# A change to a kernel

A Trainium2 kernel in Tile. Each change is traced through the code before it is run; then its result is given, and at the end why.

## The inputs

From the reference program:

~~~python
D_MODEL = 2048
BATCH = 1
SEQ = 512
DEPTH = 1
DEC_BATCH = 8
DEC_SEQ = 4
PAST_LEN = 1024
PAGE_SIZE = 128
HEAD_DIM = 128
N_HEADS = D_MODEL // HEAD_DIM
NSA_HEADS = N_HEADS // 2
FOX_HEADS = N_HEADS - NSA_HEADS
NSA_KV_HEADS = NSA_HEADS // 4
NSA_GROUP = NSA_HEADS // NSA_KV_HEADS
NSA_WIDTH = NSA_HEADS * HEAD_DIM
FOX_WIDTH = FOX_HEADS * HEAD_DIM
MIX_WIDTH = NSA_WIDTH + FOX_WIDTH
CMP_BLOCK = 32
SEL_BLOCK = 64
SEL_TOPK = 16
WINDOW = 512
Q_BLOCK = 128
FORCED_SCORE = 1e4
RMS_EPS = 1e-6
IN_SPLITS = (NSA_WIDTH, 6 * NSA_KV_HEADS * HEAD_DIM, 3 * NSA_HEADS, NSA_WIDTH,
             FOX_WIDTH, FOX_WIDTH, FOX_WIDTH, FOX_HEADS, FOX_WIDTH)
IN_COLS = sum(IN_SPLITS)
kernel_name = 'nsa_fox_parallel_heads_step'
_drawn_inputs = setup_inputs
def setup_inputs(seed: int = 0) -> dict:
    key = jax.random.key(seed)
    ks = jax.random.split(key, 16)
    f32 = jnp.float32
    n_pages = PAST_LEN // PAGE_SIZE
    n_used = DEC_BATCH * n_pages
    n_pool = (5 * n_used + 3) // 4
    w_buf = min(WINDOW, PAST_LEN)
    nrm = jax.random.normal
    x_prompt = nrm(ks[0], (BATCH, SEQ, D_MODEL), f32)
    x_sample = nrm(ks[1], (DEC_BATCH, DEC_SEQ, D_MODEL), f32)
    cache_nsa_kv = nrm(ks[2], (DEPTH, n_pool, PAGE_SIZE, 4, NSA_KV_HEADS, HEAD_DIM), f32)
    cache_fox_kv = nrm(ks[3], (DEPTH, n_pool, PAGE_SIZE, 2, FOX_HEADS, HEAD_DIM), f32)
    cache_fox_logf = jax.nn.log_sigmoid(2.0 + nrm(ks[4], (DEPTH, n_pool, PAGE_SIZE, FOX_HEADS), f32))
    state_nsa_win = nrm(ks[5], (DEPTH, DEC_BATCH, w_buf, 2, NSA_KV_HEADS, HEAD_DIM), f32)
    page_table = jax.random.permutation(ks[6], n_pool)[:n_used].reshape(DEC_BATCH, n_pages).astype(jnp.int32)
    norm_in = 1.0 + 0.01 * nrm(ks[7], (DEPTH, D_MODEL), f32)
    w_in = nrm(ks[8], (DEPTH, D_MODEL, IN_COLS), f32) * D_MODEL ** -0.5
    b_gate = 0.1 * nrm(ks[9], (DEPTH, 3 * NSA_HEADS), f32)
    b_forget = 2.0 + 0.1 * nrm(ks[10], (DEPTH, FOX_HEADS), f32)
    cmp_pe = 0.1 * nrm(ks[11], (DEPTH, 2, CMP_BLOCK, HEAD_DIM), f32)
    cmp_w = nrm(ks[12], (DEPTH, 2, CMP_BLOCK, HEAD_DIM, HEAD_DIM), f32) * (CMP_BLOCK * HEAD_DIM) ** -0.5
    w_out = nrm(ks[13], (DEPTH, MIX_WIDTH, D_MODEL), f32) * MIX_WIDTH ** -0.5
    norm_final = 1.0 + 0.01 * nrm(ks[14], (D_MODEL,), f32)
    return {'x_prompt': x_prompt, 'x_sample': x_sample, 'cache_nsa_kv': cache_nsa_kv,
            'cache_fox_kv': cache_fox_kv, 'cache_fox_logf': cache_fox_logf,
            'state_nsa_win': state_nsa_win, 'page_table': page_table,
            'norm_in': norm_in, 'w_in': w_in, 'b_gate': b_gate, 'b_forget': b_forget,
            'cmp_pe': cmp_pe, 'cmp_w': cmp_w, 'w_out': w_out, 'norm_final': norm_final}
def setup_inputs(seed=0):
    import zlib
    import numpy as np
    out = dict(_drawn_inputs(seed))
    spreads = {}
    factors = {'norm_in': 5.581, 'b_gate': 7.805, 'norm_final': 31.033, 'cmp_pe': 4.721}
    for name, (base, spread) in spreads.items():
        noise = np.random.default_rng([zlib.crc32(name.encode()), seed]).standard_normal(out[name].shape)
        drawn = base * np.exp(spread * noise) if base else spread * noise
        out[name] = __import__('jax').numpy.asarray(drawn.astype(out[name].dtype))
    for name, factor in factors.items():
        out[name] = (out[name] * factor).astype(out[name].dtype)
    return out
~~~

## The kernel

This version passes the check below. Parts that the changes do not touch are left out, as marked.

~~~python
from contextlib import ExitStack, contextmanager
import concourse.bass as bass
import concourse.tile as tile
from concourse import mybir
from concourse._compat import with_exitstack
F32 = mybir.dt.float32
F32R = mybir.dt.float32r
I32 = mybir.dt.int32
AF = mybir.ActivationFunctionType
OP = mybir.AluOpType
AX = mybir.AxisListType
P = 128
NEG = -1e30
SCALE = 128.0 ** -0.5
D = 2048
KT = 16
SEQ = 512
NB = 8
NT = 4
TOK = 544
# ... lines 21 to 31 left out
class Clock:
    HOP = 0.25
    def __init__(self):
        self.t = dict(pe=0.0, dve=0.0, act=0.0, pool=0.0, sp=0.0)
        self.bus = self.ring = 0.0
        self.slot, self.wr, self.rd, self.plane, self.parts = {}, {}, {}, {}, {}
        self.end = 0.0
        self.stall = {}
        self.who = ""
    def key(self, ap):
        n = ap.tensor.name
        return (n, ap.offset // self.plane[n]) if n in self.plane else self.slot.get(n)
    def keys(self, ap):
        k, part = self.key(ap), self.parts.get(ap.tensor.name)
# ... lines 46 to 51 left out
    def ready(self, ap):
        return max(max(self.wr.get(k, (0.0, 0))[0], self.rd.get(k, (0.0, 0))[0]) for k in self.keys(ap)) + self.HOP
    def cost(self, eng, op, out, ins, accum):
        if eng == "pe":
# ... lines 56 to 64 left out
        if eng == "act":
            return 0.19 + 0.00081 * n + (0.19 if accum else 0.0)
        if eng == "dve" and op == "transpose":
            return 0.15 + n * 0.00105
        if eng == "dve":
# ... lines 70 to 72 left out
    def note(self, eng, op, a, k):
        aps = [x for x in a if isinstance(x, bass.AP)] + [k[n] for n in ("in_", "bias", "scale") if isinstance(k.get(n), bass.AP)]
        outs = []
        if "out" in k:
            outs.append(k["out"])
        else:
            outs.append(aps.pop(0))
        accum = k.get("accum_out")
        if accum is not None:
            outs.append(accum)
        start = self.t[eng]
        reads = [s for x in aps for s in self.keys(x)]
        writes = [s for x in outs for s in self.keys(x)]
        for s in reads:
            w = self.wr.get(s)
            if w:
                start = max(start, w[0] + (self.HOP if w[1] != eng else 0.0))
        for s in writes:
            for d in (self.wr, self.rd):
                w = d.get(s)
                if w and not ("dma" in op and w[1] == "dma"):
                    start = max(start, w[0] + (self.HOP if w[1] != eng else 0.0))
        dma = "dma" in op
        if eng == "pe" and start > self.t[eng] + 0.02:
            self.stall[self.who] = self.stall.get(self.who, 0.0) + start - self.t[eng]
        if dma:
            if eng == "pool":
                self.t[eng] = start = start + (1.04 if "indirect" in op else 0.75)
            else:
                self.ring = start = max(start, self.ring) + 0.47
                self.t[eng] += 0.06
            size = 4.0 * max(x.shape[0] * elems(x) for x in outs)
            self.bus = max(self.bus, start + 0.65) + size / 320e3
            end = self.bus + 1.0
            eng = "dma"
        else:
            end = start + self.cost(eng, op, outs[0], aps, accum is not None)
            self.t[eng] = end
            self.end = max(self.end, end + self.HOP)
        for s in reads:
            if s:
                self.rd[s] = max(self.rd.get(s, (0.0, 0)), (end, eng))
        for s in writes:
            if s:
                self.wr[s] = (end, eng)
class Engine:
    def __init__(self, clock, eng, name):
        self.clock, self.eng, self.name = clock, eng, name
    def __getattr__(self, op):
        fn = getattr(self.eng, op)
        def call(*a, **k):
            self.clock.note(self.name, op, a, k)
            return fn(*a, **k)
        return call
class Engines:
    def __init__(self, nc, clock):
        self.nc = nc
        for attr, name in (("tensor", "pe"), ("vector", "dve"), ("scalar", "act"), ("gpsimd", "pool"), ("sync", "sp")):
            setattr(self, attr, Engine(clock, getattr(nc, attr), name))
    def __getattr__(self, n):
        return getattr(self.nc, n)
class Tiles:
    def __init__(self, clock, pl, name):
        self.clock, self.pl, self.name, self.count = clock, pl, name, {}
    def tile(self, shape, dtype, name, tag=None, bufs=1):
        tag = tag or name
        t = self.pl.tile(shape, dtype, name=name, tag=tag, bufs=bufs)
        n = self.count.get(tag, 0)
        self.count[tag] = n + 1
        self.clock.slot[t.tensor.name] = (self.name, tag, n % bufs)
        return t
    def free_at(self, tag, bufs, ahead=0):
        k = (self.name, tag, (self.count.get(tag, 0) + ahead) % bufs)
        return max(self.clock.wr.get(k, (0.0, 0))[0], self.clock.rd.get(k, (0.0, 0))[0])
class Streams:
    AHEAD = 0.5
    def __init__(self, clock):
        self.clock = clock
        self.items = []
        self.flags = set()
        self.left = {"tr": 2, "nat": 2}
    def add(self, gen, front=False, filler=False):
# ... lines 155 to 157 left out
        else:
            self.items.append(s)
    def pump(self):
        c = self.clock
        moved = again = False
        while True:
            again = False
            for s in list(self.items):
# ... lines 166 to 172 left out
                c.end = now
                c.who = s["gen"].__name__
                try:
                    r = next(s["gen"])
                except StopIteration:
                    self.items.remove(s)
                    c.who = ""
                    continue
                c.who = ""
# ... lines 182 to 184 left out
                elif isinstance(r, tuple):
                    s["flags"] = r
                elif isinstance(r, list):
                    s["at"] = max(c.ready(x) for x in r)
                elif callable(r):
                    s["test"] = r
                elif not s["filler"]:
                    s["at"] = c.end
            if not again:
                return moved
    def take(self, n=1):
        yield lambda: self.left["tr"] >= n and all(self.psum.free_at("tr", 2, i) + 0.1 <= self.clock.t["pe"] for i in range(n))
# ... lines 197 to 204 left out
    def until(self, done):
        idle = 0
        while not done():
# ... lines 208 to 210 left out
            self.clock.t["pe"] += 0.1
            self.clock.stall["idle"] = self.clock.stall.get("idle", 0.0) + 0.1
# ... lines 213 to 222 left out
def trunk_step(ctx, tc, x_prompt, x_sample, cache_nsa_kv, cache_fox_kv, cache_fox_logf, state_nsa_win,
# ... lines 224 to 226 left out
    clock = Clock()
    nc = Engines(tc.nc, clock)
# ... lines 229 to 231 left out
    def tile_pool(name, **kw):
        with tc.tile_pool(name=name, bufs=1, **kw) as pl:
            yield Tiles(clock, pl, name)
# ... lines 235 to 240 left out
    S = Streams(clock)
    S.psum = psum
    flags = S.flags
    def scratch(name, shape):
        ap = nc.dram_tensor(name, shape, F32, kind="Internal").ap()
        clock.plane[ap.tensor.name] = elems(ap)
# ... lines 247 to 250 left out
    m_scr = scratch("scr_m", [16, P, TOK])
    z_scr = scratch("scr_z", [32, P, TOK])
# ... lines 253 to 260 left out
    def con_rows(*parts):
        rows = dict(t=[[0, 4], [0, 8], [1, 4]], h=[[0, 4], [1, 8], [0, 4]], b=[[1, 4], [0, 8], [0, 4]],
                    k=[[32, 4], [16, 2], [0, 4], [1, 4]], i8=[[1, 8]], i14=[[1, 14]], nb=[[1, 8], [0, 4]], nt=[[0, 8], [1, 4]],
                    n32=[[32, 32]], jj=[[1, SEQ]], rel=[[-P, 4], [32, 16]], sel=[[4, 4], [0, 8], [1, 4]])
        n = 0
        for part, names in zip(parts, (("t", "h", "b", "k"), ("i8", "i14", "nb", "nt", "n32", "rel", "sel"), ("jj",))):
            a = n
            for name in names:
# ... lines 269 to 271 left out
                iota(part[:, n - a:n - a + w], rows[name], dict(i14=1, rel=31).get(name, 0), 0)
# ... lines 273 to 282 left out
    def cp(out, in_, scale=1.0):
        nc.scalar.activation(out, in_, AF.Copy, scale=scale)
# ... lines 285 to 289 left out
    def split(*parts):
        for hi, lo, src, *sc in parts:
            cp(hi, src, *sc)
# ... lines 293 to 299 left out
    def mm(out, a, b, start=True, stop=True):
        nc.tensor.matmul(out, a, b, start=start, stop=stop, skip_group_check=True)
# ... lines 302 to 308 left out
    tri_le = cst.tile([P, P], F32, name="tri_le")
    nc.vector.tensor_scalar(tri_le, jp, 0.0, None, op0=OP.is_ge)
# ... lines 311 to 314 left out
    ones = cst.tile([P, P], F32, name="ones")
    nc.vector.memset(ones, 1.0)
    bias32 = cst.tile([P, 32], F32, name="bias32")
    w_0 = []
    h_hi = keep.tile([P, KT, TOK], F32R, name="h_hi")
    h_lo = keep.tile([P, KT, TOK], F32R, name="h_lo")
    def by_rows(t):
        clock.parts[t.tensor.name] = (KT * TOK, TOK)
        return t
    by_rows(h_hi), by_rows(h_lo)
# ... lines 325 to 327 left out
    lf_p = keep.tile([P, 4, 8], F32, name="lf_p")
# ... lines 329 to 331 left out
    rsb = keep.tile([P, TOK], F32, name="rsb")
    tiles = []
    raws, wsp, later = {}, {}, []
    W_RAW, W_AHEAD = 4, 2
    def w_dma(m):
# ... lines 337 to 339 left out
        spec = tiles[t]
        raws[m] = raw = wts.tile([P, 4, P], F32, name="raw", bufs=W_RAW)
        src = spec["w"]
        ld = src.shape[-1]
        c = spec.get("rows", (0, 1, 2, 3))[c]
        for (col, n, at) in spec["cols"]:
# ... lines 346 to 353 left out
    def w_split(m, part):
# ... lines 355 to 357 left out
        n = tiles[t]["m"]
        raw = raws[m][:, :, :n]
        if part == 0:
            wsp[m] = [wts.tile([P, 4, P], F32R, name=w, bufs=W_AHEAD + 1) for w in ("whi", "wlo")]
            cp(wsp[m][0][:, :, :n], raw)
        else:
            low(*(x[:, :, :n] for x in wsp[m]), raw)
            del raws[m]
            w_dma(m + W_RAW)
    def run_tiles(t0, t1):
        for t in range(t0, t1):
            spec = tiles[t]
            if t == 0:
                S.need("begun")
            if t - 2 >= 0:
                S.need(f"post{t - 2}")
            n = spec["m"]
# ... lines 375 to 380 stand in the diff
                m = t * 4 + c
                if t == 0:
                    S.need(*[f"x{c * 4 + kk}" for kk in range(4)])
                    for hf, cut in enumerate(cuts):
                        sl = slice(*cut)
                        for b in (h_hi, h_lo):
                            for kk in range(4):
                                mm(ps[hf][kk * 32:kk * 32 + 32], w_0[0][:, m * 4 + kk], b[:, c * 4 + kk, sl].bitcast(F32),
                                   c == 0 and b is h_hi, c == 3 and b is h_lo)
                            S.pump()
                    w_split(m + W_AHEAD, 0)
                    w_split(m + W_AHEAD, 1)
                    if c == 3:
                        for hf, cut in enumerate(cuts):
                            cp(zt[:, slice(*cut)], ps[hf])
                        flags.add("t0")
                    S.pump()
                    continue
                hi, lo = wsp.pop(m)
                if "rows" in spec:
                    S.need(*[f"h{spec['rows'][c] * 4 + kk}" for kk in range(4)])
                for hf, cut in enumerate(cuts):
                    sl = slice(*cut)
                    for kk in range(4):
                        k = spec.get("rows", (0, 1, 2, 3))[c] * 4 + kk
                        mm3(ps[hf][:n], (hi[:, kk, :n], lo[:, kk, :n]), (h_hi[:, k, sl], h_lo[:, k, sl]),
                            c == 0 and kk == 0, c == 3 and kk == 3)
# ... lines 408 to 424 stand in the diff
            S.pump()
    def store_natural(zt, dst_p, dst_s, keep_at=None):
        yield from S.take_nat()
        nat = stg.tile([P, TOK // 32, 32], F32, name="nat", bufs=2)
        yield [nat]
        nc.vector.transpose(nat.rearrange("p t f -> p (t f)"), zt)
        yield
        by_token = lambda ap, at, row, q: dram(ap, at + q * 32, [[row, 32], [32 * row, SEQ // 32], [1, 32]])
        for q in range(4):
            rows = nat[q * 32:q * 32 + 32]
            nc.sync.dma_start(by_token(*dst_p, q), rows[:, :SEQ // 32])
            if len(dst_s.ap) == 4:
                nc.sync.dma_start(dram(dst_s, q * 32, list(dst_s.ap)[1:]), rows[:, SEQ // 32])
            if keep_at is not None:
                nc.sync.dma_start(by_token(n_scr, keep_at * SEQ * P, P, q), rows[:, :SEQ // 32])
        if len(dst_s.ap) == 3:
            nc.sync.dma_start(dst_s, nat[:, SEQ // 32])
# ... lines 442 to 452 left out
    def post_qn(h):
        def f(zt):
            nc.sync.dma_start(z_scr[h], zt)
# ... lines 456 to 458 left out
    def post_nkv(slot, kvh):
        def f(zt):
            if slot in (2, 4):
                nc.sync.dma_start(z_scr[28 + (slot - 2) + kvh], zt)
            yield from store_natural(zt, *dst_nsa(slot, kvh), {0: 12 + kvh, 1: 14 + kvh, 3: 8 + kvh, 5: 10 + kvh}.get(slot))
            flags.add(f"nkv{slot}{kvh}")
        return f
    def post_qf(h):
        def f(zt):
            nc.sync.dma_start(z_scr[8 + h], zt)
            nc.vector.tensor_scalar(qs_f[:, h, :], zt[:, SEQ:TOK], SCALE, None, op0=OP.mult)
# ... lines 470 to 472 left out
    def post_kf(h):
        def f(zt):
            nc.sync.dma_start(z_scr[16 + h], zt)
            nc.vector.tensor_copy(ks_f[:, h, :], zt[:, SEQ:TOK])
            yield from store_natural(zt, *dst_fox(h, 0))
            flags.add(f"k{h}")
        return f
    def post_vf(h):
        def f(zt):
            yield from store_natural(zt, *dst_fox(h, 1), h)
            flags.add(f"v{h}")
        return f
    def post_gf(zt):
        yield from S.take()
        ps = tr_tile([P, 5, 32])
        for i in range(5):
            m = P if i < 4 else 32
            mm(ps[:m, i, :], zt[:, i * P:i * P + m], w_0[1])
        flags.add("post0")
        yield "rsb"
# ... lines 493 to 497 left out
        for i in range(5):
            m = P if i < 4 else 32
            nc.vector.scalar_tensor_tensor(z[:m, i, :], ps[:m, i, :], rs[:m, i:i + 1], bias32[:m], op0=OP.mult, op1=OP.add)
# ... lines 501 to 513 left out
        ef = e[:, :, 24:]
        u = t(gb, 120, 8)
        nc.vector.tensor_scalar(u, ef, 1.0, None, op0=OP.add)
        l = t(gb, 160, 8)
        nc.scalar.activation(l, u, AF.Ln)
        r = t(gb, 200, 8)
        nc.vector.tensor_scalar(r, u, 1.0, None, op0=OP.subtract)
        nc.vector.tensor_tensor(r, ef, r, op=OP.subtract)
        ru = t(gb, 240, 8)
        nc.vector.reciprocal(ru, u)
        nc.vector.tensor_tensor(r, r, ru, op=OP.mult)
        yield
        nc.vector.tensor_tensor(l, l, r, op=OP.add)
        nc.vector.tensor_scalar(a, zf, 0.0, None, op0=OP.min)
        nc.vector.tensor_tensor(lf_p, a[:, :4], l[:, :4], op=OP.subtract)
        nc.vector.tensor_tensor(lf_s, a[:32, 4], l[:32, 4], op=OP.subtract)
        yield
        nc.sync.dma_start(dram(fox_logf_prompt, 0, [[8, P], [8 * P, 4], [1, 8]]), lf_p)
# ... lines 532 to 540 stand in the diff
        yield from S.take()
        pt = tr_tile([8, 4, P])
        for i in range(4):
            nc.tensor.transpose(pt[:, i, :], dcum[:, i, :], ident)
        yield
        yield from S.take_nat()
        dt_ = stg.tile([P, TOK // 32, 32], F32, name="nat", bufs=2).rearrange("p t f -> p (t f)")[:8, :SEQ].rearrange("p (a b) -> p a b", a=4)
        nc.vector.tensor_copy(dt_, pt)
        S.put()
        yield
        nc.sync.dma_start(d_scr, dt_.rearrange("p a b -> p (a b)"))
        S.put_nat()
        flags.add("gf")
    def load(t, src):
        nc.sync.dma_start(t, src)
        return t
    def load_page(t, cache, i, rows):
        x = i // 8 % 2
# ... lines 559 to 571 left out
    def pair(pl, shape, name, bufs=1):
        return [pl.tile(shape, F32R, name=name + x, tag=name + x, bufs=bufs) for x in "hl"]
    def fox_prompt(pl, hh):
# ... lines 575 to 580 left out
        def apply():
            for h in heads:
# ... lines 583 to 587 left out
                for pr in range(2):
# ... lines 589 to 618 left out
                    cp(ot, acc)
# ... lines 620 to 623 left out
        for h in heads:
# ... lines 625 to 636 left out
            for pr in range(2):
# ... lines 638 to 640 left out
                for il in range(2):
# ... lines 642 to 646 left out
                    ps = tr_tile([P, SEQ])
                    mm3(ps[:, :nn], (q[0][:, i * P:n], q[1][:, i * P:n]), (k[0][:, :nn], k[1][:, :nn]), True, True)
                    p = pl.tile([P, 256 + 256 * pr], F32, name=f"fp{pr}", bufs=2)
                    pp.append(p)
# ... lines 651 to 653 left out
                    yield [ps, p]
                    nc.vector.tensor_tensor(p[:, i * P:n], p[:, i * P:n], cmask, op=OP.add)
                    st = pl.tile([P, 4], F32, name="fst", bufs=4)
                    ss.append(st)
                    nc.vector.tensor_tensor_reduce(p[:, :n], ps[:, :n], p[:, :n], 1.0, -3e38, OP.add, OP.max,
# ... lines 659 to 669 left out
                jobs.append(pp)
# ... lines 671 to 678 left out
    def fox_sample_setup():
        sm = fxk.tile([32, 6, 32], F32, name="sm")
        brow, same, incl, low, valid, fmask = (sm[:, i, :] for i in range(6))
# ... lines 682 to 690 left out
        nc.vector.tensor_scalar(same, brow, bcol, None, op0=OP.is_equal)
        nc.vector.tensor_tensor(incl, same, tri_le[:32, :32], op=OP.mult)
        nc.vector.tensor_tensor(low, same, tri_gt[:32, :32], op=OP.mult)
        nc.vector.tensor_scalar(valid, jp[:32, :32], 0.0, None, op0=OP.is_le)
        nc.vector.tensor_tensor(valid, valid, same, op=OP.mult)
        nc.vector.tensor_scalar(fmask, valid, 1e30, -1e30, op0=OP.mult, op1=OP.add)
        irep = fxk.tile([32, 4, 32], F32, name="irep")
        nc.vector.tensor_copy(irep, ident[:32, None, :32].to_broadcast([32, 4, 32]))
        FS.update(incl=incl, low=low, fmask=fmask, irep=irep.rearrange("p g a -> p (g a)"))
# ... lines 700 to 723 left out
        for x in range(4):
            rows = [t[:, x // 2, x % 2 * 4:x % 2 * 4 + 4].rearrange("p k a -> p (k a)") for t in (lg, cs)]
            mm(tq[:, x, :], rows[0], tri_gt, x == 0, False)
            mm(tq[:, x, :], rows[1], ones, False, x == 3)
        yield
        sf = fx.tile([P, 1040], F32, name="ft", bufs=2)[:, :512]
        cp(sf, tq.rearrange("p k j -> p (k j)"))
# ... lines 731 to 736 left out
    def fox_sample(hh):
        seq = [(0, bq, kq * 4 + k) for kq in range(2) for bq in range(2) for k in range(4)]
        seq += [(1, bq, kb) for bq in range(2) for kb in range(8)]
        pages, at = {}, [0, 0]
# ... lines 741 to 748 left out
                                  lambda c: c[0, :, 1, hs, :].rearrange("p h d -> p (h d)"))
                    else:
                        gather(pg[:, b], dram(cache_fox_kv, 0, [[512, n_pool * 512], [1, 512]]),
                               IX["f"][hh][:, bq * 8 + kb, b:b + 1])
                at[0] += 1
        qb = fx.tile([P, 4, 4, 64], F32, name="fqb")
        nc.vector.memset(qb, 0.0)
        yield ("fs_setup",)
        ahead()
        yield tuple(f"{n}{4 * hh + g}" for g in range(4) for n in "qk")
        s = fx.tile([P, 1056], F32, name="fss")
        load(s[:, :1024], dram(f_scr, hh * 32 * 1024, [[1024, 32], [0, 4], [1, 1024]]))
        for b in range(4):
            for db in range(4):
                nc.vector.tensor_copy(
                    qb[b * 32:b * 32 + 32, db].rearrange("p g (q c) -> p g q c", q=2)[:, :, :, b * 4:b * 4 + 4],
                    qs_f[db * 32:db * 32 + 32, hs].rearrange("p g (q c) -> p g q c", q=2)[:, :, :, b * 4:b * 4 + 4])
# ... lines 766 to 771 stand in the diff
        for g in range(4):
            q = slice(g * 32, g * 32 + 32)
            mm(tn[q, :32], qs_f[:, hh * 4 + g, :], ks_f[:, hh * 4 + g, :], False, False)
            mm(tn[q, :32], FS["incl"], lm[:, g, :], False, False)
            mm(tn[q, 32:33], FS["incl"], lf_s[:, hh * 4 + g:hh * 4 + g + 1], False, True)
        yield
        dcol = fx.tile([P, 1], F32, name="dcol", bufs=2)
        nc.vector.tensor_copy(s[:, 1024:], tn[:, :32])
        nc.vector.tensor_copy(dcol, tn[:, 32:33])
        S.put()
        def scores(acc, half, bq, kp, t):
            for c in range(2):
                db = half * 2 + c
                for g in range(4):
                    mm(acc[g * 32:g * 32 + 32, kp * 256:(kp + 1) * 256], qb[:, db, g, bq * 16:bq * 16 + 32],
                       t.rearrange("p k (a g c i) -> p g c k a i", a=4, g=4, c=2)[:, g, c], bq == 0 and db == 0, bq == 1 and db == 3)
        for kq in range(2):
            acc = psum.tile([P, SEQ], F32, name="accv", tag="accv", bufs=1)
# ... lines 790 to 804 left out
            sl = s[:, kq * 512:(kq + 1) * 512]
            nc.vector.scalar_tensor_tensor(sl, acc, dcol, sl, op0=OP.add, op1=OP.add)
# ... lines 807 to 819 left out
        for kq in range(2):
# ... lines 821 to 825 left out
            for k in range(4):
                o = (kq * 4 + k) * P
                (cp if k % 2 else nc.vector.tensor_copy)(turn(pt[:, o:o + P]), flat(tp[:, k, :]))
# ... lines 829 to 836 left out
        for bq in range(2):
# ... lines 838 to 841 left out
            for kb in range(8):
                pg = pages.pop(at[1])
                yield [pg, pt, acc]
                for b in range(4):
                    o = kb * P + (bq * 4 + b) * 16
                    mm(acc[b * 32:b * 32 + 32], pt[:, o:o + 32], pg[:, b], kb == 0, False)
# ... lines 848 to 850 left out
            for b in range(4):
                o = (bq * 4 + b) * 16
                mm(acc[b * 32:b * 32 + 32], pn[:, o:o + 32], vsn, False, True)
            yield
            cp(ob, acc)
# ... lines 856 to 867 left out
    def compress(pl):
# ... lines 869 to 891 left out
        for kv in range(2):
# ... lines 893 to 907 left out
            for v in range(2):
                sl = slice(v * 16, v * 16 + 16)
                yield from split((cb[0][:, :, sl], cb[1][:, :, sl], cq[:, :, sl]))
            ps, psc = s_tile([P, SEQ]), s_tile([34, P])
            def products(s, c, w, X):
                cc = s * 2 + c
                mm3(ps, (w[0][:, c, :], w[1][:, c, :]), (X[0][:, c, :], X[1][:, c, :]), cc == 0, cc == 31)
                mm3(psc, (cb[0][:, cc, :], cb[1][:, cc, :]), (w[0][:, c, :], w[1][:, c, :]), cc == 0, cc == 31)
            prev = None
            for s in range(17):
                if s < 16:
# ... lines 919 to 926 left out
                    for bh in range(2):
# ... lines 928 to 936 left out
                        parts.append((o[0], o[1], t.rearrange("p (a c i) -> p c a i", c=2, i=32)))
# ... lines 938 to 946 left out
            cp(pn, psc)
# ... lines 948 to 957 left out
            src = ps.rearrange("p (b v n) -> p v b n", b=8, v=2)
# ... lines 959 to 966 left out
            else:
# ... lines 968 to 977 left out
                cp(vn, tp)
                vq = pl.tile([16, 2, P], F32, name="vq")
                cp(vq, tq)
# ... lines 981 to 985 left out
    def nsa_prompt(pl):
# ... lines 987 to 999 left out
        def apply():
            for kvh in range(2):
# ... lines 1002 to 1010 left out
                for _ in range(8):
# ... lines 1012 to 1017 left out
                    for j in range(nj + 2):
# ... lines 1019 to 1029 left out
                        elif j == nj:
# ... lines 1031 to 1051 left out
                    cp(ot, acc.rearrange("p (g t) -> p g t", g=2))
# ... lines 1053 to 1057 left out
        for kvh in range(2):
# ... lines 1059 to 1064 left out
            for br in range(2):
                t = load(pl.tile([P, SEQ], F32, name="nz", bufs=2), z_scr[(28 if br == 0 else 30) + kvh][:, :SEQ])
                yield [t]
                sl = slice(br * P, (br + 1) * P)
                yield from split((K[0][:, :, sl], K[1][:, :, sl], t.rearrange("p (j k) -> p j k", k=P)))
            kb = kc[:, None, kvh * 16:kvh * 16 + 16].to_broadcast([P, 4, 16])
            yield from split((K[0][:, :, 256:272], K[1][:, :, 256:272], kb))
            for pr in range(2):
# ... lines 1073 to 1076 left out
                for g in range(2):
# ... lines 1078 to 1080 left out
                    bias.append(b)
# ... lines 1082 to 1084 left out
                    q.append(qq)
                yield
                for i in range(4):
# ... lines 1088 to 1101 left out
                    for g in range(2):
                        lhs = tuple(q[g][x][:, i * P:n] for x in range(2))
                        st = pl.tile([P, 8], F32, name="nst", bufs=4)
                        ss.append(st)
                        for c, (ja, jb) in enumerate(chunks):
                            ps = s_tile([P, SEQ])
                            yield [ps]
                            w = (jb - ja) * 256
                            end = c == len(chunks) - 1
                            if end and w == 256:
                                mm3(ps[:, :272], lhs, tuple(K[x][:, ja, :272] for x in range(2)), True, True)
                                sc_ = ps[:, 256:272]
                            else:
                                mm3(ps[:, :w], lhs, tuple(K[x][:, ja:jb, :256] for x in range(2)), True, True)
                            if end and w == 512:
# ... lines 1117 to 1120 left out
                            sv = ps[:, :w].rearrange("p (j r k) -> p r j k", r=2, k=P)
# ... lines 1122 to 1127 left out
                            if end:
# ... lines 1129 to 1139 left out
                    nc.vector.tensor_tensor(pc, pc, sc[:, 0:2, None].to_broadcast([P, 2, 16]), op=OP.subtract)
# ... lines 1141 to 1147 left out
                    nc.vector.tensor_tensor(pc, pc, sc[:, 2:4, None].to_broadcast([P, 2, 16]), op=OP.mult)
                    scale(1)
                    jobs.append((h0, i, pg, pc))
        yield "nsap"
    def nsa_sample(pl):
# ... lines 1153 to 1155 left out
        qz = load(T("qz", [P, 8, 32]), dram(z_scr, SEQ, [[TOK, P], [P * TOK, 8], [1, 32]]))
        ks = load(T("ks", [P, 4, 32]), dram(z_scr, 28 * P * TOK + SEQ, [[TOK, P], [P * TOK, 4], [1, 32]]))
# ... lines 1158 to 1169 left out
        def page_in():
            if pages:
# ... lines 1172 to 1174 left out
                got.append(t)
        def win_in():
            if wins:
                part, b, half = wins.pop()
                wgot.append(load(T("wk", [P, 2, 256], SWK), dram(
# ... lines 1180 to 1184 left out
        sel_v = con_load(T("sel_v", [32, P]), "sel")
# ... lines 1186 to 1214 left out
            nc.vector.tensor_scalar(sf[:, 1, :], r[:2, 0, :], -1.0, -1024.0 + 512 * x, op0=OP.mult, op1=OP.add)
            nc.vector.tensor_scalar(sf[:, 1, :], sf[:, 1, :], ab[:, 1:2], ab[:, 0:1], op0=OP.mult, op1=OP.add)
            nc.vector.tensor_tensor(srow[:, x, :], sf[:, 1, :], sf[:, 0, :], op=OP.mult)
        yield
        qv = T("qv", [P, 2, 4, 32])
        nc.scalar.activation(qv, jp[:, :1, None, None].to_broadcast([P, 2, 4, 32]), AF.Copy, scale=0.0)
        for _ in range(SWK - 1):
            win_in()
        yield
        for grp in range(2):
            kc = load(T("kvc", [P, 2, 256]), kc_scr)
            eqb = T("eqb", [P, 1], 2)
            nc.vector.tensor_scalar(eqb, bcol, float(4 * grp), None, op0=OP.add)
            for v in range(2):
                nc.vector.tensor_scalar(qv[:, v, :, v * 16:v * 16 + 16].rearrange("p b (g t) -> p b g t", t=4),
                                        qz[:, v * 4:v * 4 + 4, grp * 16:grp * 16 + 16].rearrange("p g (b t) -> p b g t", t=4),
                                        SCALE, None, op0=OP.mult)
# ... lines 1232 to 1237 stand in the diff
            gm, relc, rb = T("gm", [P, 3, 8]), T("relc", [P, 256]), T("rb", [P, 40])
            nc.vector.tensor_scalar(rb[:, :8], i8, eqb, NEG, op0=OP.not_equal, op1=OP.mult)
            nc.vector.tensor_scalar(rb[:, 8:], n32, float(31 - 1024), tcol, op0=OP.add, op1=OP.subtract)
            nc.vector.tensor_tensor(relc.rearrange("p (b n) -> p b n", b=8), rb[:, :8, None].to_broadcast([P, 8, 32]),
                                    rb[:, None, 8:].to_broadcast([P, 8, 32]), op=OP.add)
            reln, okn, ok2 = T("reln", [P, 32]), T("okn", [P, 32]), T("ok2", [P, 32])
            nc.vector.tensor_scalar(reln, nnb[:, 1, :], tcol, None, op0=OP.subtract)
            nc.vector.tensor_scalar(okn, nnb[:, 0, :], eqb, None, op0=OP.is_equal)
            nc.vector.scalar_tensor_tensor(ok2, reln, 0.0, okn, op0=OP.is_le, op1=OP.mult)
            nc.vector.tensor_tensor(reln, reln, ok2, op=OP.mult)
            nc.vector.tensor_scalar(ok2, ok2, 1e30, -1e30, op0=OP.mult, op1=OP.add)
            nc.vector.tensor_tensor(reln, reln, ok2, op=OP.add)
            yield
            nc.vector.tensor_tensor(gm, tg.rearrange("p (h r) -> p r h", r=3), hm[:, None, :].to_broadcast([P, 3, 8]), op=OP.mult)
            S.put()
            gr = T("gr", [P, 3], 2)
            nc.vector.tensor_reduce(gr, gm, axis=AX.X, op=OP.add)
            PT = T("PT", [P, 14, P])
            ps = s_tile([P, 256])
            yield [kc]
            for v in range(2):
                mm(ps, qall[v], kc[:, v, :], v == 0, v == 1)
            yield
            st, pcs = T("sst", [P, 16], 2), T("t2", [P, 256])
            nc.vector.scalar_tensor_tensor(pcs, relc, slope, ps, op0=OP.mult, op1=OP.add)
# ... lines 1263 to 1275 left out
            mm(tsc, G, scr)
# ... lines 1277 to 1288 left out
            for br in range(2):
                nk = 1024 if br == 0 else 512
                ps = [s_tile([P, SEQ]) for _ in range(nk // SEQ)]
                prev = None
                def scores_of(half, kt):
                    dst = ps[half // 2]
                    for v in range(2):
                        for bb in range(4):
                            mm(dst[bb * 32:bb * 32 + 32, (half % 2) * 256:(half % 2) * 256 + 256], qv[:, v, bb, :], kt[:, bb, v, :],
                               v == 0 and half % 2 == 0, False)
                    if half % 2:
                        mm(dst, srow[:, 1 if br else half // 2, :], jrow, False, True)
                yield list(ps)
                for half in range(nk // 256):
                    kt = pl.tile([P, 4, 2, 256], F32, name="skt", bufs=2)
                    for bb in range(4):
# ... lines 1305 to 1318 left out
                        (cp if bb % 2 else nc.vector.tensor_copy)(kt[:, bb], tp.rearrange("p v k d -> p v (k d)"))
# ... lines 1320 to 1326 left out
                for v in range(2):
                    mm(tn, qall[v], ks[:, br * 2 + v, :], v == 0, v == 1)
# ... lines 1329 to 1336 left out
                if br == 0:
                    for x in range(2):
                        nc.vector.tensor_tensor_reduce(p[:, x * SEQ:(x + 1) * SEQ].rearrange("p (k c) -> p k c", c=64),
                                                       ps[x].rearrange("p (k c) -> p k c", c=64),
                                                       mb[:, x * 8:x * 8 + 8, None].to_broadcast([P, 8, 64]), 1.0,
                                                       st[:, 5 + 3 * x:6 + 3 * x], OP.add, OP.max,
                                                       accum_out=st[:, 8 - 4 * x:9 - 4 * x])
                else:
                    nc.vector.tensor_tensor(p[:, :4], ps[0][:, :4], wmask, op=OP.add)
                    nc.vector.tensor_copy(p[:, 4:nk], ps[0][:, 4:nk])
# ... lines 1347 to 1359 left out
                for b0 in range(0, nk // P, 4):
# ... lines 1361 to 1365 left out
                    (cp if b0 == 0 else nc.vector.tensor_copy)(PT[:, 8 * br + b0:8 * br + b0 + 4], tp)
# ... lines 1367 to 1376 left out
            def values(k, srcs, n=P, first=False, last=False):
                for bb in range(4):
                    mm(acc[bb * 32:bb * 32 + 32], PT[:n, k, bb * 32:bb * 32 + 32], srcs[bb], first, last)
# ... lines 1380 to 1397 left out
            cp(orw, acc)
# ... lines 1399 to 1404 left out
            for v in range(2):
                nc.vector.tensor_copy(o_s[:, v * 4:v * 4 + 4, grp * 16:grp * 16 + 16].rearrange("p g (b t) -> p b g t", t=4),
                                      tp[:, v, :].rearrange("p (b h t) -> p b h t", b=4, h=8)[:, :, v * 4:v * 4 + 4, :])
            S.put()
        flags.add("nsas")
    MX = {}
    def post_z(hd):
        def f(zt):
            if "mx" in MX:
                nc.scalar.activation(MX["mx"][:, hd, :], zt, AF.Silu)
                MX["kept"].add(hd)
            else:
                nc.scalar.activation(zt, zt, AF.Silu)
                yield
                nc.sync.dma_start(m_scr[hd], zt)
            flags.add(f"z{hd}")
            yield
# ... lines 1422 to 1433 stand in the diff
    def turn_in(hd):
        yield (f"mix{hd}", "in_done")
        m = MX["mx"][:, hd, :]
        cp(h_hi[:, hd, :], m)
        low(h_hi[:, hd, :], h_lo[:, hd, :], m)
        flags.add(f"h{hd}")
    def post_y(n, r0=0, r1=4, smp=True):
        nr = r1 - r0
        got = []
        def ahead():
            if fin and not got:
                got.append(load(fin.tile([P, 4, P], F32, name="xr", bufs=2)[:, :nr],
                                dram(x_prompt, r0 * P * D + n * P, [[D, P], [D * P, nr], [1, P]])))
                if smp:
                    got.append(load(fin.tile([32, P], F32, name="xs", bufs=2), dram(x_sample, n * P, [[D, 32], [1, P]])))
        def f(zt):
            yield "fin"
            ahead()
            xr, xs = got[0], got[-1]
            sl = slice(n * P, (n + 1) * P)
            yield from S.take(2)
            psn = tr_tile([P, 4, P])[:, :nr]
            for i in range(nr):
                nc.tensor.transpose(psn[:, i, :], zt[:, (r0 + i) * P:(r0 + i + 1) * P], ident)
            if smp:
                pss = tr_tile([32, P])
                nc.tensor.transpose(pss, zt[:, SEQ:TOK], ident)
            yield
            nc.vector.tensor_tensor(res[:, r0:r1, sl], psn, xr, op=OP.add)
            if smp:
                nc.vector.tensor_tensor(res[:32, 4, sl], pss, xs, op=OP.add)
            S.put(2)
            yield
            for i in [*range(r0, r1)] + [4] * smp:
                m = P if i < 4 else 32
                jk = fin.tile([P, P], F32, name="fjk", bufs=2)
                nc.scalar.activation(jk[:m], res[:m, i, sl], AF.Square, accum_out=ssq[:m, i, n:n + 1])
            yield
            nc.vector.tensor_tensor(res[:, r0:r1, sl], res[:, r0:r1, sl], nfb[:, None, sl].to_broadcast([P, nr, P]), op=OP.mult)
            if smp:
                nc.vector.tensor_tensor(res[:32, 4, sl], res[:32, 4, sl], nfb[:32, sl], op=OP.mult)
        f.ahead = ahead
        return f
    def finish(r0, r1, smp, last):
        yield tuple(f"post{t}" for t in range(n_in, last + 1))
# ... lines 1479 to 1484 left out
        for i in range(a, b):
            m = P if i < 4 else 32
            for q in range(2):
                sl = slice(q * 1024, (q + 1) * 1024)
                if q == 0:
                    nc.vector.tensor_scalar(res[:m, i, sl], res[:m, i, sl], rso[:m, i - a:i - a + 1], None, op0=OP.mult)
                else:
                    nc.scalar.activation(res[:m, i, sl], res[:m, i, sl], AF.Copy, scale=rso[:m, i - a:i - a + 1])
                for x in range(2 * q, 2 * q + 2):
                    later.append((y_prompt if i < 4 else y_sample, (i * P * D if i < 4 else 0) + x * 512, m, i, x))
# ... lines 1495 to 1499 left out
        dst, at, m, i, x = later.pop(0)
# ... lines 1501 to 1510 left out
    def add_tile(w, cols, post):
        tiles.append({"w": w, "cols": cols, "m": sum(c[1] for c in cols), "post": post})
    def add_in(col, post):
        add_tile(w_in2, [(col, P, 0)], post)
# ... lines 1515 to 1523 left out
    n_in = len(tiles)
    for n in range(KT - N_TWO):
        add_tile(w_out2, [(n * P, P, 0)], post_y(n))
    for rows, cut in (((2, 4, True), (256, TOK)), ((0, 2, False), (0, 256))):
# ... lines 1528 to 1531 left out
    for t in range(n_in, len(tiles)):
        tiles[t]["rows"] = (0, 1, 2, 3)
    def start():
        with tile_pool("pre") as pre:
# ... lines 1536 to 1538 left out
            clock.parts[xt.tensor.name] = (4 * D, D)
# ... lines 1540 to 1547 left out
            clock.parts[ss.tensor.name] = (5, 1)
# ... lines 1549 to 1561 left out
            nc.vector.tensor_tensor(hs, ts, gT[:, :, None].to_broadcast([P, KT, 32]), op=OP.mult)
            cp(h_hi[:, :, SEQ:], hs)
# ... lines 1564 to 1575 left out
                nc.vector.scalar_tensor_tensor(h_lo[:, k, :SEQ], tp, g, h_hi[:, k, :SEQ], op0=OP.mult, op1=OP.subtract)
                flags.add(f"x{k}")
                if k == 3:
                    flags.add("begun")
            yield "t0"
            for i in range(4):
                if i != 1:
                    nc.scalar.activation(jk("a"), xt[:, :, i, :], AF.Square, accum_out=ss[:, i:i + 1])
                else:
                    nc.vector.tensor_tensor_reduce(jk("d"), xt[:, :, i, :], xt[:, :, i, :], 1.0, 0.0, OP.mult, OP.add,
                                                   accum_out=ss[:, i:i + 1])
            yield [ss]
            rstd_of(ss, 5, rs, tmp)
            yield
            dg = pre.tile([P, 5, P], F32, name="dg")
            for i in range(5):
                m = P if i < 4 else 32
# ... lines 1593 to 1600 stand in the diff
            flags.add("rsb")
        flags.add("started")
    IX = {}
    def index_tiles():
        ptb = big().bitcast(I32)[:, :64]
        pid = fsk.tile([64, 1], I32, name="pid")
        nc.gpsimd.dma_start(ptb, dram(page_table, 0, [[0, P], [1, 64]]))
        nc.gpsimd.dma_start(pid, dram(page_table, 0, [[1, 64], [1, 1]]))
        w_0.append(fx.tile([P, 1040], F32, name="ft", bufs=2)[:, :512].rearrange("p (k n) -> p k n", n=32))
        for (col, n, at) in tiles[0]["cols"]:
            nc.gpsimd.dma_start(w_0[0][:, :, at:at + n], dram(w_in[0], col, [[w_in.shape[-1], P], [P * w_in.shape[-1], KT], [1, n]]))
        jr, sm, jk = (big() for _ in range(3))
        pat = [jr[:, i * P:(i + 1) * P] for i in range(4)]
        for t, p in zip(pat, ([[1, 4], [0, 8], [32, 4]], [[0, 4], [1, 8], [0, 4]], [[0, 4], [4, 32]], [[1, 4], [0, 32]])):
            iota(t, p, 0, 0)
        i8, steps, rows4 = sm[:, :8], sm[:, 8:16], sm[:, 16:20]
        iota(i8, [[1, 8]], 0, 0)
        iota(steps, [[16, 8]], 0, 0)
        iota(rows4, [[4 * 32, 4]], 0, 0)
        at, ptf, sel = sm[:, 64:128].rearrange("p (a b) -> p a b", a=8), sm[:, 128:192], sm[:, 192:256]
# ... lines 1621 to 1627 left out
        w_0.append(fx.tile([P, 32], F32, name="id4", tag="lm"))
# ... lines 1629 to 1634 left out
        nc.vector.tensor_tensor(at, ptk, isk[:, None, :].to_broadcast([P, 8, 8]), op=OP.mult)
        ptc = fsk.tile([P, 8], F32, name="ptc")
        nc.vector.tensor_reduce(ptc, at, axis=AX.X, op=OP.add)
        for q in range(2):
            nc.vector.tensor_tensor(sel[:, q * 32:q * 32 + 32].rearrange("p (k b) -> p k b", b=4),
                                    ptf[:, q * 32:q * 32 + 32].rearrange("p (b k) -> p k b", b=4),
                                    isb[:, None, :].to_broadcast([P, 8, 4]), op=OP.mult)
        rows = sel.rearrange("p (k b) -> p k b", b=4)
# ... lines 1643 to 1645 left out
        for hh in range(2):
# ... lines 1647 to 1649 left out
            nc.vector.tensor_tensor(rows, rows4[:, None, :].to_broadcast([P, 16, 4]), pf[:, :, None].to_broadcast([P, 16, 4]), op=OP.add)
# ... lines 1651 to 1654 left out
        for kv in range(2):
            cidx[kv] = fsk.tile([P, 8, 8], I32, name=f"ci{kv}")
            nc.vector.tensor_scalar(cb_, cb_, 4.0 if kv == 0 else 1.0, float(kv), op0=OP.mult, op1=OP.add)
            nc.vector.tensor_tensor(at, steps[:, None, :].to_broadcast([P, 8, 8]), cb_[:, :, None].to_broadcast([P, 8, 8]), op=OP.add)
# ... lines 1659 to 1667 left out
    def last_stage():
        nonlocal fin, res, ssq, nfb
        yield ("fox", "mx")
        fin = pool("fin")
        res = fin.tile([P, 5, D], F32, name="res")
        clock.parts[res.tensor.name] = (5 * D, D // 2)
# ... lines 1674 to 1676 left out
        flags.add("fin")
    fin = res = ssq = nfb = None
    side = dict(side="right")
    if True:
        fsk = pool("fsk")
        fxk = ctx.enter_context(tile_pool("fxk", **side))
        fxs = ExitStack()
        fx = fxs.enter_context(tile_pool("fx", **side))
        qs_f = fxk.tile([P, 8, 32], F32, name="qs_f")
        ks_f = fxk.tile([P, 8, 32], F32, name="ks_f")
        ptrow = fsk.tile([1, 64], I32, name="ptrow")
        def nsa():
            yield ("idx", "started")
            with tile_pool("phc") as pl:
                yield from compress(pl)
            with tile_pool("phn") as pl:
                yield from nsa_prompt(pl)
# ... lines 1694 to 1700 stand in the diff
            for hh in range(2):
                if hh:
                    fx = fxs.enter_context(tile_pool("fx", **side))
                yield from fox_sample(hh)
                fxs.close()
                with tile_pool("phf", **side) as pl:
                    yield from fox_prompt(pl, hh)
            flags.add("fox")
        S.add(start(), front=True)
        S.add(index_tiles(), front=True)
        S.add(fox_sample_setup())
        S.add(fox())
        S.add(nsa())
        for hd in range(16):
            S.add(mix(hd))
            S.add(turn_in(hd))
        S.add(last_stage())
        run_tiles(0, n_in)
        flags.add("in_done")
        S.need("mx")
    run_tiles(n_in, len(tiles))
# ... lines 1722 to 1726 left out
def kernel(**inputs):
# ... lines 1728 to 1732 left out
    for name in _INS:
        a = _np.ascontiguousarray(inputs[name])
        arrays[f"in_{name}"] = a
        args.append(nc.dram_tensor(f"in_{name}", a.shape, mybir.dt.from_np(a.dtype), kind="ExternalInput").ap())
    for i, shape in enumerate(_OUTS):
        args.append(nc.dram_tensor(f"out_{i}", shape, F32, kind="ExternalOutput").ap())
# ... lines 1739 to 1742 left out
~~~

## The check

Each version is built for the chip and then run in the instruction-level simulator with its race detector on. The run must end, and the outputs must be finite and agree with the reference within bounds. A version can fail by a data race, a semaphore race, a deadlock, NaN or inf, wrong values, a read of memory that it has not written, or a refusal by the build. The simulator fills memory that was never written with NaN and refuses most reads of bytes that still belong to an earlier tile. Tile gives a tile its slot at its first write; tiles of one tag take their slots in the order in which the code first writes them, while other ready work may be reordered; a deadlock over slots is found when the kernel is built.

## Change 1, to the kernel above

~~~diff
--- before.py
+++ after.py
@@ -375,6 +375,7 @@
             zt = stg.tile([P, TOK], F32, name="zt", bufs=2)
             cuts = spec.get("cuts", ((0, HALF), (HALF, TOK)))
             ps = [psum.tile([P, b - a], F32, name="pz", tag="pz", bufs=2) for a, b in cuts]
+            raw_part = []
             if t >= n_in:
                 spec["post"].ahead()
             for c in range(4):
@@ -408,17 +409,25 @@
                         if kk == 3 and c == 3:
                             if 1 < t < n_in:
                                 S.need("rsb")
+                            elif t == 1:
+                                raw_part.append(sl)
+                            late = max(clock.t["dve"], clock.t["pe"]) > max(clock.t["act"], clock.t["pe"]) + 0.2
+                            if not 1 < t < n_in:
+                                (cp if late else nc.vector.tensor_copy)(zt[:n, sl], ps[hf][:n])
+                            elif late:
+                                cp(zt[:n, sl], ps[hf][:n])
+                                raw_part.append(sl)
+                            else:
                                 nc.vector.tensor_tensor(zt[:n, sl], ps[hf][:n], rsb[:n, sl], op=OP.mult)
-                            else:
-                                cp(zt[:n, sl], ps[hf][:n])
                         if hf == len(cuts) - 1 and kk % 2 == 0:
                             w_split(m + W_AHEAD, kk // 2)
                         S.pump()
-            def post(t=t, spec=spec, zt=zt):
+            def post(t=t, spec=spec, zt=zt, raw_part=raw_part):
                 yield [zt]
                 if t == 1:
                     yield "rsb"
-                    nc.vector.tensor_tensor(zt, zt, rsb, op=OP.mult)
+                for sl in raw_part:
+                    nc.vector.tensor_tensor(zt[:, sl], zt[:, sl], rsb[:, sl], op=OP.mult)
                 yield from spec["post"](zt)
                 flags.add(f"post{t}")
             S.add(post(), front=True)
@@ -532,9 +541,9 @@
         nc.sync.dma_start(dram(fox_logf_sample, 0, [[8, 32], [1, 8]]), lf_s)
         yield from S.take()
         pd = tr_tile([P, 4, 8])
-        for i in range(4):
-            for j in range(i + 1):
-                mm(pd[:, i, :], tri_le if j == i else ones, lf_p[:, j, :], j == 0, j == i)
+        mm(pd, tri_le, lf_p, True, False)
+        for j in range(3):
+            mm(pd[:, j + 1:], ones, lf_p[:, j, None, :].to_broadcast([P, 3 - j, 8]), False, j == 2)
         yield
         nc.vector.tensor_copy(dcum, pd)
         S.put()
@@ -766,6 +775,7 @@
         lm = fx.tile([32, 4, 32], F32, name="lm")
         nc.vector.tensor_tensor(lm, FS["low"][:, None, :].to_broadcast([32, 4, 32]),
                                 lf_s[:, hs, None].to_broadcast([32, 4, 32]), op=OP.mult)
+        yield [lm]
         yield from S.take()
         tn = tr_tile([P, 40])
         mm(tn[:, :32], FS["irep"], FS["fmask"], True, False)
@@ -1232,6 +1242,7 @@
             qall = [qv[:, v].rearrange("p b r -> p (b r)") for v in range(2)]
             sel = T("sel", [32, P])
             nc.vector.tensor_scalar(sel, sel_v, float(-16 * grp), None, op0=OP.is_equal)
+            yield [sel]
             yield from S.take()
             tg = tr_tile([P, 24])
             mm(tg, sel, gat_s)
@@ -1422,12 +1433,15 @@
         return f
     def mix(hd):
         yield (f"z{hd}", "mx", f"nsap{hd}" if hd < 8 else f"foxp{hd - 8}")
+        yield lambda: MX["free"] > 0
+        MX["free"] -= 1
         m = MX["mx"][:, hd, :]
         if hd not in MX["kept"]:
             load(m, m_scr[hd])
         oz = load(MX["pl"].tile([P, SEQ], F32, name="oz", bufs=4), o_scr[hd])
         yield [oz, m]
         nc.vector.tensor_tensor(m[:, :SEQ], m[:, :SEQ], oz, op=OP.mult)
+        MX["free"] += 1
         yield "nsas" if hd < 8 else f"foxs{(hd - 8) // 4}"
         nc.vector.tensor_tensor(m[:, SEQ:], m[:, SEQ:], o_s[:, hd, :], op=OP.mult)
         flags.add(f"mix{hd}")
@@ -1593,8 +1607,7 @@
                 nc.vector.tensor_scalar(dg[:m, i, :m], ident[:m, :m], rs[:m, i:i + 1], None, op0=OP.mult)
             yield [dg]
             pa, pb = (psum.tile([P, w], F32, name="pre", tag=tag, bufs=1) for w, tag in ((SEQ, "accv"), (32, "acc")))
-            for i in range(4):
-                mm(pa[:, i * P:(i + 1) * P], ones, dg[:, i, :])
+            mm(pa, ones, dg[:, :4].rearrange("p i t -> p (i t)"))
             mm(pb, ones[:32], dg[:32, 4, :32])
             nc.vector.tensor_copy(rsb[:, :SEQ], pa)
             nc.vector.tensor_copy(rsb[:, SEQ:], pb)
@@ -1694,7 +1707,7 @@
             with tile_pool("phs") as pl:
                 yield from nsa_sample(pl)
             pl = ctx.enter_context(tile_pool("mxp"))
-            MX.update(mx=by_rows(pl.tile([P, 16, TOK], F32, name="mx")), pl=pl, kept=set())
+            MX.update(mx=by_rows(pl.tile([P, 16, TOK], F32, name="mx")), pl=pl, kept=set(), free=4)
             flags.add("mx")
         def fox():
             nonlocal fx
~~~

### Trace

1. Hunks in order.
   - `run_tiles` creates a list `raw_part` per tile.
   - The last product of each half now picks ACT or DVE for the `pz` to `zt` evacuation; `post` multiplies the recorded slices by `rsb`.
   - `post_gf` forms `pd` [P, 4, 8] in four matmuls instead of ten.
   - `fox_sample` gains `yield [lm]`, and `nsa_sample` gains `yield [sel]`.
   - `mix` gains a count `MX["free"]`, set to 4, around tag `oz` with bufs=4.
   - The `rsb` broadcast into `pa` (tag `accv`) becomes one matmul of 512 columns.

2. Is each `zt` scaled exactly once? For t=0 the c loop ends in `continue`, so `raw_part` stays empty and `post` multiplies nothing. The old `post` also multiplied only for t=1, and `post_gf` applies `rs` itself. For t=1 the `elif t == 1` branch appends `sl` at hf=0 and at hf=1, giving (0, HALF) and (HALF, TOK). `not 1 < t < n_in` holds, so a plain copy is made by `cp` or `tensor_copy`, and `post` waits on "rsb" and multiplies both slices. Together they cover 0 to 544 as the old single multiply did.

3. For a middle tile such as t=5, `S.need("rsb")` runs first. If `late` holds, `cp` writes the raw slice and `sl` is appended; otherwise the `tensor_tensor` scales during evacuation and nothing is appended. A half is therefore scaled once on either branch, and mixed choices between the two halves are recorded separately. For t at or beyond `n_in` neither append is reached, so output tiles stay unscaled as before. The last tile, with `cuts` of (0, 256), copies only its slice.

4. Does a later loop trip change the list a pending `post` reads? `raw_part = []` binds a new list each t, and `post` takes it as a default argument after the c loop has filled it. The multiply uses all of `zt[:, sl]`, while the evacuation writes `[:n]`. `add_in` passes `(col, P, 0)`, so n=128 for those tiles; the t=0 tile, loaded as 32 columns into `w_0[0]`, is never in the list. All rows read have been written.

5. Are the engines legal? `tensor_copy` reads fp32 PSUM and writes fp32 SBUF, and `cp` does the same on ACT. The multiply in `post` has two SBUF inputs starting at partition 0, hence one quadrant, so the different-quadrant hang described by the Trainium skill's VectorE page does not arise. `pz` is accessed by PE and then by a single reader engine per half, and each tile has its own bank. Tile generates the waits between those different engines.

6. Can the new DVE evacuation wait on something emitted later? It needs the matmuls already issued on `ps[hf]` and the `zt` slot. The slot belongs to t-2, and `S.need(f"post{t - 2}")` stands before the allocation. For t=2 that is `post0`, which `post_gf` sets after its matmuls reading `zt`. For t=3 it is `post1`, added after all of that post's instructions. The readers of the old slot are thus already in the code.

7. `pd`: the first matmul, start True, writes all 32 columns of all 128 partitions with `tri_le.T @ lf_p`. Then j=0 adds `ones.T @ lf_0` to rows i=1..3, with output [P, 3, 8] and a broadcast operand [P, 3, 8]. j=1 adds lf_1 to i=2..3, and j=2 adds lf_2 to i=3. Row 3 gets tri on lf_3 plus lf_0, lf_1 and lf_2; row 0 gets only tri on lf_0. This equals the old sums.

8. Do the written bits agree? By the Trainium skill's PSUM page, `first_mm` clears the bank's bits for the written quadrants and sets those of the written columns; later matmuls without it accumulate. All later targets lie within columns 8..31, already set. No second start occurs in this group. The broadcast is a zero step in a free dimension of the moving operand, with partitions still in dim 0. The last stop covers only row 3, but `mm` passes `skip_group_check=True`, and that page gives `last_mm` no observable effect.

9. `pa`: `dg` is [P, 5, P]. For i=0..3, m=128, so `dg[:m, i, :m]` writes each full 128 by 128 block, off-diagonal zeros included through `ident`. `dg[:, :4]` flattens to 512 contiguous columns, and the result is 512 fp32, exactly one 2 KiB bank. The unwritten part of block 4 is not read by it; `pb` still reads only `dg[:32, 4, :32]`. Column i*128+t receives rs of token t in block i, unchanged.

10. `yield [lm]`: `lm` is written before the yield, and `ready` only looks up clock keys for a tile that `fx.tile` registered. `lm` shares its tag with `id4`, read through `w_0[1]` in `post_gf`. Does the yield move the write ahead of that read? No, the yield comes after the `lm` write, whose guard on the "q" and "k" flags is unchanged; those flags need tiles past t=2 and so `post0`. `fx` is only rebound by `fox` itself, which is suspended here. `yield [sel]` sits likewise after the write of `sel`; the body of `T` is left out, but neighbouring lines yield `[kc]` from the same helper.

11. `mix`: can the count starve? The "mx" flag is raised after `MX.update(... free=4)`, so the key exists. A first stream sees 4 and leaves 3; a fourth leaves 0; a fifth waits in the lambda. Each holder waits only on `[oz, m]`, a clock time, then multiplies and adds 1. It returns the count before waiting on "nsas" or "foxs", so no holder waits for a stream that needs the count. After 16 heads it is 4 again. `pump` stores a callable in `s["test"]`, as `take` uses it; the lines applying the test are left out.

12. Could two streams pass at free=1 together? Generators run one at a time, and the decrement is the first statement after resumption. If tests were evaluated in advance, an extra `oz` load would merely wait for a slot, as the earlier ungated version could. Heads finish in a flexible order, but each multiply takes its data only from its own load and from `m`.

13. The forecast is a pass. The riskiest new access is the in-place `zt[:, sl]` multiply over a half that ACT left raw. It is closed by the per-half `raw_part.append(sl)` and by `S.need("rsb")` or `yield "rsb"` before it. What remains is the altered stream order from changed clock values, for which no printed line shows a failing wait.

Verdict before the run: it passes the check (chance of passing: 86 in 100).

### Result

The version passed the check. It also gave the right result on a Trainium2 chip.

## Why change 1 passed

A near version deadlocked:

~~~text
DeadlockException: Deadlock detected!
Tile oz_14607 (needed by I-14608, InstDMACopy from kernel.py::135) is waiting for a slot of tag 'oz' (without tag= or offset=, a tile's tag is its name) of pool 'mxp' (bufs=4); all of that tag's slots are held by oz_14595, oz_14598, oz_14601, oz_14604.
If the tiles on a line above must be live at the same time, raise bufs= for their tag or give some of them another tag.
  line 1755, in kernel: with tile.TileContext(nc) as tc:
~~~

From that version to this one (the hunks that bear on the fault; 6 others are left out):

~~~diff
--- before.py
+++ after.py
@@ -1440,4 +1434,6 @@
     def mix(hd):
         yield (f"z{hd}", "mx", f"nsap{hd}" if hd < 8 else f"foxp{hd - 8}")
+        yield lambda: MX["free"] > 0
+        MX["free"] -= 1
         m = MX["mx"][:, hd, :]
         if hd not in MX["kept"]:
@@ -1446,4 +1442,5 @@
         yield [oz, m]
         nc.vector.tensor_tensor(m[:, :SEQ], m[:, :SEQ], oz, op=OP.mult)
+        MX["free"] += 1
         yield "nsas" if hd < 8 else f"foxs{(hd - 8) // 4}"
         nc.vector.tensor_tensor(m[:, SEQ:], m[:, SEQ:], o_s[:, hd, :], op=OP.mult)
@@ -1711,5 +1708,5 @@
                 yield from nsa_sample(pl)
             pl = ctx.enter_context(tile_pool("mxp"))
-            MX.update(mx=by_rows(pl.tile([P, 16, TOK], F32, name="mx")), pl=pl, kept=set())
+            MX.update(mx=by_rows(pl.tile([P, 16, TOK], F32, name="mx")), pl=pl, kept=set(), free=4)
             flags.add("mx")
         def fox():
~~~

The weakest place is the `oz` tag, `name="oz", bufs=4`, which sixteen `mix` streams share. A `mix` stream emits its `load`, suspends at `yield [oz, m]`, and emits the multiply that ends its `oz` tile's use only when resumed. `pump` may resume other `mix` streams in between. The near version has no gate. Its message shows a fifth tile, `oz_14607`, first written by DMA `I-14608`, waiting while four earlier tiles hold all four slots. The cycle itself is not named. Likely the multiplies come later in the code, behind work that depends on something queued behind the waiting load.

In the passing version, `yield lambda: MX["free"] > 0` and `MX["free"] -= 1` stand before the load. `MX["free"] += 1` stands after the multiply, and `free=4` equals `bufs=4`. A fifth load is therefore emitted only after one holder's last read is already in the code. The count returns before the wait on `"nsas"` or `foxs`, so it cannot starve.

The rule that a tile takes its slot at its first write, in code order per tag, comes from the check; the slot shortage comes from the message. The kernel before the change has no gate either and passes; its clock-driven stream order may have kept a fifth load behind a release, which the printed lines do not show. The two runs do not isolate the gate from the other differences.

The scaling also holds: each raw half is recorded in `raw_part` and multiplied by `rsb` once.

The trace in hindsight. The forecast was right. Step 11 decided it: four permits for four slots, returned after the multiply and before the later wait.

Step 12 is false: "an extra `oz` load would merely wait for a slot". In the near version a fifth load against four held slots gave a build deadlock, not a harmless wait. So the trace proved that the gate cannot starve but missed what the gate prevents.

Steps 11 and 12 rest on left-out lines of `pump` for when the test is applied; step 10 rests on left-out tile order for "past t=2", and on the left-out body of `T`. The pass settles the build-time doubt about altered stream order for this version, and the chip run gave the right result.

To carry over. When several generator streams share a tag and suspend between a tile's first write and its last read, check that no more first writes than `bufs` can be emitted before a last read is in the code, and that any counting gate returns its permit right after that read and before any further wait.
